# A change to a kernel

A Trainium2 kernel in Tile. Each change is traced through the code before it is run; then its result is given, and at the end why.

## The inputs

From the reference program:

~~~python
D_MODEL = 1024
BATCH = 1
SEQ = 512
DEPTH = 1
CHUNK = 64
N_META = 16
Q_BLOCK = 128
D_MIX = D_MODEL
FOX_HEADS = 8
FOX_HEAD_DIM = 64
FOX_WIDTH = FOX_HEADS * FOX_HEAD_DIM
HG_HEADS = 4
HG_EXPAND = 128
HG_HEAD_V = (D_MIX - FOX_WIDTH) // HG_HEADS
HG_K = HG_HEADS * HG_EXPAND
HG_V = HG_HEADS * HG_HEAD_V
D_FF = -(-8 * D_MODEL // (3 * 256)) * 256
EPS = 1e-6
MASK_VALUE = -1e30
LOG_F_MIN = -30.0
IN_SIZES = (FOX_WIDTH, FOX_WIDTH, FOX_WIDTH, FOX_HEADS, HG_K, HG_K, HG_V, HG_V)
IN_COLS = sum(IN_SIZES)
DEPTH_2 = 2
CONV_WIDTH = 3
D_CONV = D_MODEL
N_RET_HEADS = 4
RET_QK_DIM = 256
RET_V_DIM = 512
D_RET_QK = N_RET_HEADS * RET_QK_DIM
D_RET_V = N_RET_HEADS * RET_V_DIM
ROPE_BASE = 10000.0
RMS_EPS = 1e-6
GN_EPS = 1e-5
D_IN = 4 * D_CONV + 2 * D_RET_QK + 2 * D_RET_V + 2 * D_MODEL
_drawn_inputs = setup_inputs
def setup_inputs(seed=0):
    out = dict(first_inputs(seed))
    for name, value in second_inputs(seed + 1).items():
        if name != "x":
            out[name + "_2"] = value
    return out
def setup_inputs(seed=0):
    import zlib
    import numpy as np
    out = dict(_drawn_inputs(seed))
    spreads = {}
    factors = {'hgrn_norm_w': 2.788, 'conv_b_2': 3.374}
    for name, (base, spread) in spreads.items():
        noise = np.random.default_rng([zlib.crc32(name.encode()), seed]).standard_normal(out[name].shape)
        drawn = base * np.exp(spread * noise) if base else spread * noise
        out[name] = __import__('jax').numpy.asarray(drawn.astype(out[name].dtype))
    for name, factor in factors.items():
        out[name] = (out[name] * factor).astype(out[name].dtype)
    return out
~~~

## The kernel

This version passes the check below. Parts that the changes do not touch are left out, as marked.

~~~python
import numpy as np
import concourse.bass as bass
import concourse.tile as tile
import concourse.bacc as bacc
from concourse import mybir
from concourse.bass_utils import run_bass_kernel_spmd
F32 = mybir.dt.float32
F32R = mybir.dt.float32r
AF = mybir.ActivationFunctionType
ALU = mybir.AluOpType
AX = mybir.AxisListType
DRAM = bass.MemoryType.DRAM
# ... lines 13 to 17 left out
KEEP = 7
FIRST = 144
WARM = 9
PAIRAHEAD = 130
EARLY = 130
FIRSTPAIR = 80
P = 128
NM = 16
NX = 512
# ... lines 27 to 43 stand in the diff
    VEC["_n"] += n
VEC["_n"] = 0
for _n, _c in (("norm_mix", 8), ("norm_ffn", 8), ("norm_final", 8), ("hgn", 1)):
    _vec(_n, _c)
for _l in range(2):
    for _n, _c in (("pre", 8), ("post", 8), ("cw", 24), ("cb", 8), ("gn", 16), ("b", 96)):
        _vec(f"{_n}{_l}", _c)
class Builder:
# ... lines 52 to 55 left out
    def open_common(self, stack):
        tc, nc = self.tc, self.nc
        self.const = stack.enter_context(tc.tile_pool(name="const", bufs=1))
        self.wp = stack.enter_context(tc.tile_pool(name="wp", bufs=1))
        self.tp = stack.enter_context(tc.tile_pool(name="tp", bufs=1))
        self.pp = stack.enter_context(tc.tile_pool(name="pp", bufs=8, space=PSUM))
# ... lines 62 to 70 left out
    def ps(self):
        return self.pp.tile([P, 512], F32, name="ps", tag="ps")
    def start(self, gen):
        c = [gen, 0]
        self.chains.append(c)
# ... lines 76 to 90 left out
    def v(self, name, i):
        a, n = VEC[name]
        if isinstance(i, slice):
# ... lines 94 to 97 left out
    def unit(self, src, pool=None, place=None, ahead=AHEAD):
        nc = self.nc
        cols = src.shape[-1]
        raw = self.wtile("raw")[:, :cols]
        if place:
            hi, lo = (x[:, :cols] for x in place)
        elif pool:
            hi, lo = (pool.tile([P, 1024], F32R, name=f"w{n}", tag=f"w{n}", bufs=KEEP)[:, :cols] for n in ("hi", "lo"))
        else:
            hi, lo = (self.wtile(n)[:, :cols] for n in ("hi", "lo"))
# ... lines 108 to 119 left out
    def split(self, hi, lo, src, eng=None):
        nc = self.nc
        nc.scalar.activation(hi, src, AF.Copy)
        (eng or nc.vector).tensor_tensor(lo, src, hi.bitcast(F32), ALU.subtract)
# ... lines 124 to 129 left out
        ps = self.ps()[:, :n]
        todo = [(hi, lo, off + j * P, kt) for hi, lo, ks, off in units for j, kt in enumerate(ks)]
        for i, (hi, lo, co, kt) in enumerate(todo):
# ... lines 133 to 142 left out
    def fproj(self, src, xs, segs, tick=True):
        hi, lo = self.unit(src)
# ... lines 145 to 148 left out
    def pair(self, sa, sb, pool, first):
        nc = self.nc
        H = 512
        parts = {}
        def split(names, src, hi, lo):
            nc.scalar.activation(hi, src, AF.Copy)
            nc.vector.tensor_tensor(lo, src, hi.bitcast(F32), ALU.subtract)
            for j, name in enumerate(names):
                parts[name] = (hi[:, j * H : j * H + H], lo[:, j * H : j * H + H])
        with self.tc.high_priority(offset=FIRSTPAIR if first else PAIRAHEAD):
# ... lines 159 to 174 left out
            split(("s2", "s3", "s4"), sf, *(pool.tile([P, 6 * HB], F32R, name=f"s{n}", tag=f"s{n}", bufs=2)[:, : 3 * H] for n in "hl"))
            split(("s1", "a22"), rb, *(self.wtile(n)[:, : 2 * H] for n in ("hi", "lo")))
        return parts
    def operands(self, xs, half, n, pool, pace, homes):
# ... lines 179 to 192 left out
        def chain():
            yield pace[0]
            for kt in (0, 2):
                t = pool.tile([P, 6 * HB], F32, name="st", tag="sh", bufs=2)
                b11, b12, b22 = (t[:, 2 * n * j : 2 * n * (j + 1)].rearrange("p (k n) -> p k n", k=2) for j in range(3))
                part = lambda name: (x[:, kt : kt + 2] for x in more[name])
# ... lines 199 to 217 left out
    def seven(self, units, X, n, pool, fourth=None):
# ... lines 219 to 232 left out
        def last(a, c, u, w, sink, part):
# ... lines 234 to 263 left out
    def tokproj(self, xs, w0, us, n):
        ps = self.ps()[:, :n]
        for kt in range(KD):
            hi, lo = us[kt // 4]
            c = (kt % 4) * n
            self.mm3(
                ps,
                (xs[0][:, kt, w0 : w0 + P], xs[1][:, kt, w0 : w0 + P]),
                (hi[:, c : c + n], lo[:, c : c + n]),
                kt == 0,
                kt == KD - 1,
            )
        return ps
    def tokproj2(self, x2, us, n):
        ps = self.ps()[: x2.shape[2], :n]
        for kt in range(KD):
            for w in range(2):
                c = (kt % 4) * n
                self.nc.tensor.matmul(
                    ps, x2[:, kt], us[kt // 4][w][:, c : c + n],
# ... lines 284 to 286 left out
    def metaproj(self, us, n):
        nc = self.nc
        ps = self.tokproj2(self.xm, us, n)
        r = self.tp.tile([P, NX], F32, name="mp", tag="sq", bufs=2)[:NM, :n]
        nc.scalar.activation(r, ps[32 : 32 + NM], AF.Copy)
        nc.vector.tensor_tensor(r, ps[:NM], r, ALU.add)
        return r
    def sqacc(self, acc, src, a, n, first, eng=None, last=False):
        nc = self.nc
        dst = acc[:, a : a + n]
        if first:
            nc.scalar.activation(dst, src, AF.Square)
        else:
            sq = self.tp.tile([P, NX], F32, name="sq", tag="sq", bufs=2)[:, :n]
            nc.scalar.activation(sq, src, AF.Square)
            if last:
                return sq
            (eng or nc.vector).tensor_tensor(dst, dst, sq, ALU.add)
    def stat(self, acc, cols, scale, eps, sq=None):
        nc = self.nc
        st = self.ps()
        k = len(cols)
        m = max(n for _, n in cols)
        for j, (a, n) in enumerate(cols):
            nc.tensor.matmul(st[:n, j : j + 1], acc[:, a : a + n], self.ones, start=True, stop=sq is None)
            if sq is not None:
                a -= cols[0][0]
                nc.tensor.matmul(st[:n, j : j + 1], sq[:, a : a + n], self.ones, start=False, stop=True)
        r = self.tp.tile([P, 8], F32, name="rs", tag="rs", bufs=2)
        nc.vector.tensor_scalar(r[:m, :k], st[:m, :k], scale, eps, ALU.mult, ALU.add)
        r2 = self.tp.tile([P, 8], F32, name="rs2", tag="rs2", bufs=3)
        nc.gpsimd.tensor_tensor(r2[:m, :k], r[:m, :k], self.mhalf[:m, :k], ALU.pow)
        return r2
    def cols(self, a, n):
        m = max(m for m in range(1, P + 1) if n % m == 0)
        return [(a + j * m, m) for j in range(n // m)]
    def spread(self, r2, cols):
        rb = self.ps()
        o = 0
        for j, (a, n) in enumerate(cols):
            self.nc.tensor.matmul(
                rb[:, o : o + n], r2[:n, j : j + 1].to_broadcast([n, P]), self.ident[:n, :n], start=True, stop=True
            )
            o += n
        return rb[:, :o]
    def normed(self, src, g, dst, a, n, rb):
        nc = self.nc
# ... lines 334 to 340 stand in the diff
        yield waits[0]
        cols = self.cols(a, n)
        r = self.stat(acc, cols, 1.0 / 1024, 1e-6, sq)
        yield waits[1]
        self.normed(src, g, dst, a, n, self.spread(r, cols))
    def block1(self, stack):
        tc, nc, d = self.tc, self.nc, self.d
        hp = stack.enter_context(tc.tile_pool(name="h", bufs=1, side="right"))
        h = hp.tile([P, KD, NT], F32, name="h")
        acc = hp.tile([P, NT], F32, name="hacc")
        with tc.tile_pool(name="b1", bufs=1) as b1:
            mixh = tuple(b1.tile([P, 4, NX], F32R, name=f"mixh{s}") for s in "hl")
            fq = b1.tile([P, 4, NX], F32, name="fq")
# ... lines 354 to 360 left out
            for u, s in ((0, 0), (0, 1), (1, 0), (2, 0), (3, 0), (1, 1), (2, 1), (3, 1)):
                a, n = X0H[s]
                if u not in us:
                    us[u] = self.unit(d["w_out"][0, u])
                for f in range(2):
                    self.out_proj(us[u], u, f, mix, h, a, n)
                    i = 2 * u + f
                    sq = self.sqacc(acc, h[:, i, NM + a : NM + a + n], NM + a, n, i == 0, last=i == KD - 1)
                    self.tick()
                    if i == KD - 1:
                        c = self.start(self.norm_chain(acc, sq, h, "norm_ffn", xs, NM + a, n, (1, 2) if s == 0 else (2, 1)))
# ... lines 372 to 374 left out
    def out_proj(self, us, u, f, m, h, a, n):
        ps = self.proj([(*us, range(4), f * 512)], m, a, n)
        hv = h[:, 2 * u + f, NM + a : NM + a + n]
        self.nc.vector.tensor_tensor(hv, ps, hv, ALU.add)
    def mixer(self, b1, h, acc, mixh, fq, fk, lf8):
# ... lines 380 to 383 left out
        xs = tuple(hx.tile([P, KD, NT], F32R, name=f"x{s}") for s in "hl")
        self.xm = hx.tile([P, KD, 48], F32R, name="xm")
        qT, og = h[:, 0:4, :NX], h[:, 4:8, :NX]
        hg = hgs.enter_context(tc.tile_pool(name="hg", bufs=1))
# ... lines 388 to 390 left out
        V = hg.tile([P, 5, 512], F32, name="V")
        M = hg.tile([P, 8, P], F32R, name="M")
# ... lines 393 to 398 left out
        with tc.tile_pool(name="lbp", bufs=1) as lp:
# ... lines 400 to 404 left out
            def split0(a, n, ks):
                for kt in ks:
                    x, g = h0[:, kt, a : a + n], self.v("norm_mix", kt)
                    hi, lo = (x_[:, kt, a : a + n] for x_ in xs)
# ... lines 409 to 411 left out
            zero = self.wtile("hi")[:, :512]
# ... lines 413 to 416 left out
            for k in range(2):
                raw, hi, lo = (self.wtile(n)[:, :1024] for n in ("raw", "hi", "lo"))
# ... lines 419 to 493 left out
        us = ([], [])
# ... lines 495 to 502 left out
        hc = hcs.enter_context(tc.tile_pool(name="hc", bufs=1))
# ... lines 504 to 508 left out
        st = [self.hgrn_step(hc, hd, t, f, omf, V, qT, og, M, Mk, mask, mixh) for hd in range(4) for t in range(5)]
# ... lines 510 to 529 left out
        fx = fxs.enter_context(tc.tile_pool(name="fx", bufs=1, side="right"))
        qk = self.fox_heads(fx)
# ... lines 532 to 534 left out
        Ve = fx.tile([P, 512], F32, name="fVe")
        nc.scalar.activation(Ve, fV[:, 4], AF.Copy)
        for t in range(4):
            src = fV[:, t]
# ... lines 539 to 563 left out
        ps = self.tokproj(xs, WIN1[t], self.vus, 256) if t else self.metaproj(self.vus, 256)
# ... lines 565 to 577 left out
        ps = self.tokproj(xs, WIN1[t], us, 260) if t else self.metaproj(us, 260)
# ... lines 579 to 585 left out
    def hgrn_step(self, hc, hd, t, f, omf, V, qT, og, M, Mk, mask, mixh):
# ... lines 587 to 642 left out
        S, o = self.S, self.ho
# ... lines 644 to 652 left out
            S2 = hc.tile([P, P], F32, name="S", tag="S", bufs=2)
# ... lines 654 to 662 left out
    def hgrn_out(self, o, og, hi, lo):
# ... lines 664 to 667 left out
        cols = self.cols(0, NX)
# ... lines 669 to 686 left out
        nc.scalar.activation(e, e, AF.Ln, bias=1.0)
# ... lines 688 to 740 left out
    def fox(self, qk, mix, fq, fk, fills, Vs, cc):
        tc, nc, d = self.tc, self.nc, self.d
        with tc.tile_pool(name="fh", bufs=1) as fh:
# ... lines 744 to 748 left out
            for i in range(32 + LAG + LAGO):
# ... lines 750 to 752 left out
                if i < 32:
                    if t == 0:
                        nxt = self.fox_head(hd + 1, qk[(hd + 1) % 2], fq, fk, cc) if hd < 7 else iter(())
                    if t == 0:
                        PT = [fh.tile([P, 3, NX], F32R, name=f"PT{s}", tag=f"PT{s}", bufs=2) for s in "hl"]
                        PT.append(fh.tile([P, P], F32, name="PTe", tag="PTe", bufs=2))
# ... lines 759 to 769 left out
    def fox_scores(self, fh, t, qk):
# ... lines 771 to 775 left out
        st = fh.tile([P, 8], F32, name="fst", tag="fst", bufs=6)
        segs = ((0, ext),) if t < 3 else ALL
# ... lines 778 to 797 left out
    def fox_turn(self, t, hd, PT, PM, meta, pt):
# ... lines 799 to 809 left out
        src = px[:, : k * P].rearrange("p (i n) -> p i n", n=P)
        hi, lo = (x[:, :k, xw] for x in PT[:2])
# ... lines 812 to 815 left out
    def fox_out(self, hd, PT, PM, mix, Vs):
# ... lines 817 to 829 left out
        hi, lo = (x[hr, hd // 2] for x in mix)
        self.split(hi, lo, po[hr])
    def ffn(self, h, acc, xs, last_chain):
# ... lines 833 to 836 left out
        SPLIT = 4
        hn = NX // 2
        HALF = (slice(NM, NM + hn), slice(NM + hn, NT))
        with tc.tile_pool(name="ff", bufs=1) as ff:
# ... lines 841 to 876 left out
            def down(i, i0, i1):
                us = []
                for a in range(i0, i1, KD):
                    k = min(KD, i1 - a)
                    hi, lo = self.unit(d["w_down"][i, :, a * P : (a + k) * P])
# ... lines 882 to 921 left out
            parts = [(i, X0) for i in range(KD - SPLIT)]
# ... lines 923 to 932 left out
    def final_chain(self, acc, acc2, sq, h, xs, wg, a, n):
        nc = self.nc
        yield 1
        cols = self.cols(a, n)
        k, m = len(cols), cols[0][1]
        st = self.ps()
        for i, x in enumerate((acc, acc2)):
            for j, (c, w) in enumerate(cols):
                o = st[:w, i * k + j : i * k + j + 1]
                nc.tensor.matmul(o, x[:, c : c + w], self.ones, start=True, stop=False)
                nc.tensor.matmul(o, sq[i][:, c - a : c - a + w], self.ones, start=False, stop=True)
        r = self.tp.tile([P, 8], F32, name="rs", tag="rs", bufs=2)
        nc.vector.tensor_scalar(r[:m, :k], st[:m, :k], 1.0 / 1024, 1e-6, ALU.mult, ALU.add)
        nc.vector.tensor_scalar(r[:m, k : 2 * k], st[:m, k : 2 * k], 1.0 / 1024, None, ALU.mult)
        nc.vector.scalar_tensor_tensor(r[:m, k : 2 * k], r[:m, :k], 1e-6, r[:m, k : 2 * k], ALU.mult, ALU.add)
        r2 = self.tp.tile([P, 8], F32, name="rs2", tag="rs2", bufs=3)
        nc.gpsimd.tensor_tensor(r2[:m, : 2 * k], r[:m, : 2 * k], self.mhalf[:m, : 2 * k], ALU.pow)
        yield 1
        both = self.spread(r2[:, k : 2 * k], cols)
        self.normed(h, wg, xs, a, n, both)
        yield 3
        rb = self.spread(r2, cols)
        for kt in range(KD):
            hv = h[:, kt, a : a + n]
            nc.vector.scalar_tensor_tensor(hv, hv, self.v("norm_final", kt), rb, ALU.mult, ALU.mult)
    def norm_chain2(self, acc, src, g, dst, a, n, more=None):
        cols = self.cols(a, n)
        r = self.stat(acc, cols, 1.0 / 1024, 1e-6, more)
        yield 1
        self.normed(src, g, dst, a, n, self.spread(r, cols))
    def layers(self, stack, h, acc, xs):
        tc = self.tc
        ybp = stack.enter_context(tc.tile_pool(name="yb", bufs=1))
        yb = ybp.tile([P, KD, NT], F32, name="yb")
        pools = []
        def pair(side):
            p = tc.tile_pool(name="xp", bufs=1, side=side)
            pools.append(p)
# ... lines 971 to 978 left out
    def layer2(self, l, h, last, acc, yb, xs, other):
        tc, nc, d = self.tc, self.nc, self.d
        w = d[f"w2_{l}"]
        B = lambda i: self.v(f"b{l}", i)
        col = {"c_h": 0, "c_b": 8, "c_c": 16, "c_z": 24, "r_q": 32, "r_k": 40, "r_z": 64, "g_a": 80, "g_b": 88}
# ... lines 984 to 991 stand in the diff
            return self.fproj(w[wu[name] + i], xs, segs, tick), B(col[name] + i)
        yc = other()
        ych, ycl = yc
        t1, t2, hn = (NM - 4, HB + 6, HB - 6) if last else (0, HB, HB)
        HALF = (slice(t1, t1 + hn), slice(t2, t2 + hn))
        all_ = slice(t1, t2 + hn)
        with tc.tile_pool(name=f"dr{l}", bufs=1, space=DRAM) as dr, tc.tile_pool(name=f"sv{l}", bufs=1) as svp:
            rot = {nm: [dr.tile([P, 2, NT], F32, name=f"r{nm}{i}") for i in range(4)] for nm in "qk"}
            zd = [dr.tile([P, NT], F32, name=f"z{i}") for i in range(16)]
            vd = [[dr.tile([P, 512], F32, name=f"v{i}_{t}") for t in range(5)] for i in range(4)]
            gd = {nm: [dr.tile([P, NT], F32, name=f"{nm}{i}") for i in range(KD)] for nm in ("g_a", "g_b", "mix")}
# ... lines 1003 to 1005 left out
            with tc.tile_pool(name=f"cv{l}", bufs=1) as cv:
                room = (lambda: self.tp.tile([P, NT], F32, name="x4", tag="acc", bufs=1), lambda: tile_("y", 1))
                X, prep, prep4 = self.operands(xs, HALF, hn, cv, (3, 5) if last else (2, 3), room)
                tile_ = lambda tag, bufs=2, extra=0: cv.tile([P, NT + extra], F32, name=tag, tag=tag, bufs=bufs)
# ... lines 1010 to 1012 left out
                x2 = []
                vn = [0]
                bvs = cv.tile([P, 512], F32, name="bv", tag="u", bufs=1)
                nv = [0]
                def values(hd, c, ts_, us=None):
                    bv = bvs[:, nv[0] % 2 * 256 : nv[0] % 2 * 256 + 256]
                    nv[0] += 1
                    cc = slice(c * 256, c * 256 + 256)
# ... lines 1021 to 1040 stand in the diff
                        vn[0] += 1
                        nc.vector.scalar_tensor_tensor(
                            v[p], ps[p], 1.0, add[p], ALU.mult, ALU.add, accum_out=sv[p, hd, t, c : c + 1]
                        )
                        nc.sync.dma_start(vd[hd][t][p, cc], v[p])
                def turned(nm, hd, n, src, a):
                    r = rots[n % 2]
                    i = 2 * hd
                    k = src[0].shape[-1]
                    c, s = cs[:, 0, a : a + k], cs[:, 1, a : a + k]
                    for half, (f1, f2, op) in enumerate(((c, s, ALU.subtract), (s, c, ALU.add))):
                        r1, r2 = r[:, half, a : a + k], rt2[:, half, a : a + k]
                        nc.vector.scalar_tensor_tensor(r1, src[0], B(col[f"r_{nm}"] + i), f1, ALU.add, ALU.mult)
                        nc.vector.scalar_tensor_tensor(r2, src[1], B(col[f"r_{nm}"] + i + 1), f2, ALU.add, ALU.mult)
                        nc.gpsimd.tensor_tensor(r1, r1, r2, op)
                    nc.sync.dma_start(rot[nm][hd][:, :, a : a + k], r[:, :, a : a + k])
                def plain_keys(hd):
                    g1, g2 = (fp("r_k", 2 * hd + j, ALL, False)[0] for j in range(2))
# ... lines 1059 to 1070 left out
                def sink(done):
                    o = [tile_("o0"), tile_("o1")]
                    def f(i, h, ps, other):
# ... lines 1074 to 1076 left out
                        elif (i, h) == (0, 1):
                            nc.scalar.activation(dst, ps, AF.Copy)
                        else:
                            nc.vector.tensor_tensor(dst, ps, other, ALU.subtract)
# ... lines 1081 to 1084 left out
                def conv_in(i):
                    def done(cc, ch):
                        u = tile_("u", 1, 2)
                        if not last:
                            nc.vector.memset(u[:, 0:2], 0.0)
                        nc.scalar.activation(cc[:, all_], cc[:, all_], AF.Identity, bias=B(col["c_c"] + i))
# ... lines 1091 to 1095 left out
                def conv_gate(i):
                    def done(cb, cz):
                        y = ys[i]
                        nc.vector.scalar_tensor_tensor(y[:, q0:], cb[:, q0:], B(col["c_b"] + i), y[:, q0:], ALU.add, ALU.mult)
                        nc.scalar.activation(cz[:, q0:], cz[:, q0:], AF.Silu, bias=B(col["c_z"] + i))
                        nc.gpsimd.tensor_tensor(y[:, q0:], y[:, q0:], cz[:, q0:], ALU.mult)
                        self.split(ych[:, i, q0:], ycl[:, i, q0:], y[:, q0:])
                    return sink(done)
                def gates(name, i, func, dst):
                    def done(*o):
                        for j in range(2):
                            nc.scalar.activation(o[j][:, q0:], o[j][:, q0:], func, bias=B(col[name] + i + j))
                            nc.sync.dma_start(dst[i + j][:, q0:], o[j][:, q0:])
                    return sink(done)
                def rope(nm, hd, n):
                    return sink(lambda *o: turned(nm, hd, n, [x[:, q0:] for x in o], q0))
                def pairs():
                    turn = [(nm, hd) for hd in range(4) for nm in ("q" if last else "kq")]
                    for i in range(KD):
                        if i < len(turn):
                            nm, hd = turn[i]
                            u = wu[f"r_{nm}"] + 2 * hd
                            yield w[u], w[u + 1], rope(nm, hd, i)
# ... lines 1119 to 1122 left out
                        nm, j = ("g_a", "g_b")[i // 4], i % 4 * 2
                        u = wu[nm] + j
                        yield w[u], w[u + 1], gates(nm, j, AF.Sigmoid, gd[nm])
                enter = self.enter
                early = ((0, 0), (0, 1), (1, 0), (1, 1))
                t1_, t2_ = (cv.tile([P, 6 * HB], F32R, name="e", tag="sh", bufs=2) for _ in range(2))
                t3_ = cv.tile([P, 6 * HB], F32R, name="e", tag="sl", bufs=2)
                t4_ = cv.tile([P, 1536], F32R, name="e", tag="sf", bufs=1)
                m = {k: [x.rearrange("p k n -> p (k n)") for x in X[k]] for k in ("n5", "n6", "m7")}
                places = ((None, None), (m["n5"], m["n6"]), (m["m7"], (t2_, t4_)), ((t1_, t3_), None))
# ... lines 1133 to 1143 stand in the diff
                if last:
                    for hd in range(4):
                        plain_keys(hd)
                self.finish(prep)
                self.seven(pairs(), X, hn, cv, prep4)
# ... lines 1149 to 1165 stand in the diff
                        self.tiles = tiles
                    def __getitem__(self, ix):
                        return self.tiles[ix[1]][:, ix[2]]
                rr3 = tuple(Rows([qk[nm][k][:, j] for nm in "qk" for j in range(2)]) for k in range(2))
                tmp = lambda: rl.tile([P, NT], F32, name="t1", tag="t1", bufs=3)
                def load_qk(hd):
                    for nm in "kq":
                        s = q0 if nm == "q" else 0
                        for half in range(2):
                            t = tmp()
# ... lines 1176 to 1195 stand in the diff
                        z = rt.tile([P, NT], F32, name="z", tag="z", bufs=4)
                        nc.sync.dma_start(z[:, q0:], zd[4 * hd + j][:, q0:])
                        zs[hd].append(z)
                def load_g(i):
                    if i < KD:
                        gas[i] = rt.tile([P, NT], F32, name="ga", tag="ga", bufs=2)
# ... lines 1202 to 1205 left out
                def conv_steps(i):
                    load_g(i + 1)
                    m = rt.tile([P, NT], F32, name="mt", tag="mt", bufs=1)
                    for ps, a, n in self.fproj(d[f"wc{l}"][i], yc, OUT if i < 3 else OUTH):
                        nc.vector.tensor_tensor(m[:, a : a + n], ps, gas[i][:, a : a + n], ALU.mult)
                        yield
                    if i < KD - 1:
                        nc.sync.dma_start(gd["mix"][i][:, q0:], m[:, q0:])
# ... lines 1214 to 1262 stand in the diff
                    return self.start(spread(oacc, 2 if last or hd == 0 else 1))
                def spread(oacc, wait):
                    yield wait
                    cols = [self.cols(a, n) for a, n in OUT]
                    r = self.stat(oacc, sum(cols, []), 1.0 / 512, 1e-5)
                    yield 1
                    k = 0
                    for (a, n), c in zip(OUT, cols):
                        nc.vector.tensor_copy(rs[:, a : a + n], self.spread(r[:, k : k + len(c)], c))
                        k += len(c)
                def gated(hd):
                    for j in range(4):
                        z = zs[hd][j]
                        nc.vector.scalar_tensor_tensor(
                            o[:, j, q0:], o[:, j, q0:], self.v(f"gn{l}", 4 * hd + j), rs[:, q0:], ALU.mult, ALU.mult
                        )
                        (nc.vector if j % 2 else nc.gpsimd).tensor_tensor(z[:, q0:], z[:, q0:], o[:, j, q0:], ALU.mult)
                    for j in range(4):
                        self.split(*(x[:, j, q0:] for x in (rr3 if hd == 3 else rr)), zs[hd][j][:, q0:])
                def load(nm, i, t):
                    nc.sync.dma_start(t[:, q0:], gd[nm][i][:, q0:])
                    return t
                def retout(hd, us):
                    for u in us:
                        hi, lo = self.unit(d[f"wr{l}"][hd, u])
                        for f in range(2):
                            i = 2 * u + f
                            y = yb[:, i, q0:]
                            if hd == 2:
                                g = load("g_b", i, tmp())
                                m = load("mix", i, tmp()) if i < KD - 1 else None
                            elif hd == 3:
                                g = load("g_b", i, rt.tile([P, NT], F32, name="z", tag="z", bufs=4))
                                t = tmp()
                            for a, n in OUT if i < KD - 1 else OUTH:
                                ps = self.proj([(hi, lo, range(4), f * 512)], rr3 if hd == 3 else rr, a, n)
                                dst = yb[:, i, a : a + n]
                                if hd == 0:
                                    nc.scalar.activation(dst, ps, AF.Copy)
                                elif hd < 3:
                                    nc.vector.tensor_tensor(dst, ps, dst, ALU.add)
                                else:
                                    nc.vector.tensor_tensor(t[:, a : a + n], ps, g[:, a : a + n], ALU.mult)
                                    nc.vector.tensor_tensor(dst, dst, t[:, a : a + n], ALU.add)
                                    if i == KD - 1:
                                        self.split(xh[:, i, a : a + n], xl[:, i, a : a + n], dst)
# ... lines 1309 to 1313 left out
                            elif hd == 3 and i < KD - 1:
                                self.split(xh[:, i, q0:], xl[:, i, q0:], y)
# ... lines 1316 to 1329 left out
                half = conv_steps(4)
                next(half)
# ... lines 1332 to 1336 left out
                for _ in half:
# ... lines 1338 to 1353 left out
        pacc = self.tp.tile([P, NT], F32, name="pacc", tag="acc", bufs=1)
        with self.tc.tile_pool(name=f"wo{l}", bufs=1) as wo:
            us = {}
            parts = [(i, s) for i in range(KD - KEEP) for s in OUTH]
            parts += [(i, s) for s in OUTH for i in range(KD - KEEP, KD)]
            for i, (a, n) in parts:
# ... lines 1360 to 1362 left out
                sq = self.sqacc(pacc, ps, a, n, i == 0, last=i == KD - 1)
                nc.scalar.activation(yb[:, i, a : a + n], ps, AF.Copy, scale=self.v(f"post{l}", i))
                self.tick()
                if i == KD - 1:
                    self.enter = self.start(self.post_chain(h, f"pre{l + 1}", last, acc, pacc, sq, yb, yc, a, n))
        return yc
    def post_chain(self, h, g, last, acc, pacc, sq, yb, nxt, a, n):
        nc, d = self.nc, self.d
        yield 1
        tail = last and a + n == NT
        cols = self.cols(a, n)
        idle = self.ps() if tail else None
        def busy(k):
            for _ in range(k if tail else 0):
                nc.tensor.matmul(idle[:, :NX // 2], nxt[0][:, 0, NM : NM + P], nxt[0][:, 0, NM : NM + NX // 2], start=True, stop=True)
        busy(3)
        r = self.stat(pacc, cols, 1.0 / 1024, 1e-6, sq)
        busy(8)
# ... lines 1381 to 1387 stand in the diff
            y, hv = yb[:, i : i + k, a : a + n], h[:, i : i + k, a : a + n]
            eng.tensor_tensor(y, y, x.rearrange("p (o t) -> p o t", o=1).to_broadcast([P, k, n]), ALU.mult)
            eng.tensor_tensor(hv, hv, y, ALU.add)
            if last:
                (nc.scalar if tail and i in (2, 5, 7) else nc.sync).dma_start(d["out"][:, i : i + k, a - NM : a - NM + n], hv)
# ... lines 1393 to 1395 left out
        if not last:
# ... lines 1397 to 1401 left out
def cols(v):
    return np.asarray(v).reshape(-1, P).T
def pack2(i, arrays, l):
    w = np.asarray(i["w_in_2"])[l]
    arrays[f"w2_{l}"] = np.concatenate([ftiles(w[:, : 48 * P]), ftiles(w[:, 64 * P :])])
    wv = w[:, 48 * P : 64 * P].reshape(2, 4, P, 4, 2, 256)
    arrays[f"wv{l}"] = wv.transpose(3, 4, 0, 2, 1, 5).reshape(4, 2, 2, P, 1024)
    arrays[f"bv{l}"] = np.asarray(i["b_in_2"])[l, 48 * P : 64 * P].reshape(4, 512)
    wr = np.asarray(i["w_ret_out_2"])[l].reshape(4, 4, P, 4, 2, P)
    arrays[f"wr{l}"] = wr.transpose(0, 3, 2, 4, 1, 5).reshape(4, 4, P, 1024)
    arrays[f"wc{l}"] = ftiles(np.asarray(i["w_conv_out_2"])[l])
    arrays[f"wo{l}"] = ftiles(np.asarray(i["w_o_2"])[l])
# ... lines 1414 to 1416 left out
def pack1(i, arrays):
    w = np.asarray(i["w_in"])[0]
# ... lines 1419 to 1424 left out
    wo = np.asarray(i["w_out"])[0].reshape(2, 4, P, 4, 2, P)
    arrays["w_out"] = wo.transpose(0, 3, 2, 4, 1, 5).reshape(2, 4, P, 1024)
    arrays["w_gate"] = ftiles(np.asarray(i["w_ffn_gate"])[0])
    arrays["w_up"] = ftiles(np.asarray(i["w_ffn_up"])[0])
    arrays["w_down"] = ftiles(np.asarray(i["w_ffn_down"])[0])
    arrays["lb_raw"] = cols(i["hgrn_lb_raw"][0])
    arrays["f_bias"] = np.asarray(i["fox_f_bias"])
    tok = np.concatenate([np.asarray(i["meta"]), np.asarray(i["x"])[0]])
    arrays["h0"] = tok.T.reshape(KD, P, NT).transpose(1, 0, 2)
    arrays["meta2"] = np.asarray(i["meta_2"]).T.reshape(KD, P, NM).transpose(1, 0, 2)
def packvec(i):
    out = [cols(i["norm_mix_w"][0]), cols(i["norm_ffn_w"][0]), cols(i["norm_final_w"]), cols(i["hgrn_norm_w"][0])]
    for l in range(2):
        out += [cols(i["pre_norm_g_2"][l]), cols(i["post_norm_g_2"][l]), cols(i["conv_w_2"][l]), cols(i["conv_b_2"][l]),
                cols(i["ret_gn_g_2"][l]), cols(i["b_in_2"][l])]
    return np.concatenate(out, axis=1)
def tables():
    f = np.float32
    a = {"ident": np.eye(P, dtype=f)}
    inv = f(10000.0) ** (-np.arange(P, dtype=f) / f(P))
    ang = np.arange(NT, dtype=f)[None, :] * inv.astype(f)[:, None]
# ... lines 1446 to 1458 stand in the diff
    M, mask = np.zeros((P, 8, P), f), np.zeros((P, 8, P), f)
    for l in range(7):
        c = 64 >> l
        bd = t // c * c
        M[:, l] = np.where((t // c) % 2 == 1, (j >= bd) & (j <= t), (j > t) & (j < bd + c))
# ... lines 1464 to 1468 left out
    a["mask"] = np.concatenate([mask[:, l][:, odd[l]] for l in range(6)] + [mask[:, 7], mask[:, 6][:, odd[6]]], axis=1)
    a["Mk"] = (j > t).astype(f)
    a["neg"] = np.where(t <= j, 0.0, -1e30).astype(f)
    a["sel"] = (t[:, None] % 32 == np.arange(8)).astype(f)
    return a
def program(tc, d):
    from contextlib import ExitStack
    with ExitStack() as st:
        b = Builder(tc, d)
        b.open_common(st)
        h, acc, xs = b.block1(st)
        b.layers(st, h, acc, xs)
def kernel(**i):
# ... lines 1482 to 1486 left out
    arrays = {f"in_{k}": np.ascontiguousarray(v) for k, v in arrays.items()}
    nc = bacc.Bacc("TRN2", target_bir_lowering=False, num_devices=1, dynamic_dma_scratch_size=1024)
    d = {k[3:]: nc.dram_tensor(k, v.shape, mybir.dt.from_np(v.dtype), kind="ExternalInput").ap() for k, v in arrays.items()}
    d["out"] = nc.dram_tensor("out", (P, KD, NX), F32, kind="ExternalOutput").ap()
# ... lines 1491 to 1493 left out
    return r.results[0]["out"].transpose(2, 1, 0).reshape(1, NX, 1024)
~~~

## The check

Each version is built for the chip and then run in the instruction-level simulator with its race detector on. The run must end, and the outputs must be finite and agree with the reference within bounds. A version can fail by a data race, a semaphore race, a deadlock, NaN or inf, wrong values, a read of memory that it has not written, or a refusal by the build. The simulator fills memory that was never written with NaN and refuses most reads of bytes that still belong to an earlier tile. Tile gives a tile its slot at its first write; tiles of one tag take their slots in the order in which the code first writes them, while other ready work may be reordered; a deadlock over slots is found when the kernel is built.

## Change 1, to the kernel above

~~~diff
--- before.py
+++ after.py
@@ -27,17 +27,16 @@
 NT = NM + NX
 HB = NT // 2
 KD = 8
-GLOB = (0, 80, 208, 336, 464)
-NROW = (80, 128, 128, 128, 64)
-WIN = (0, 80, 208, 336, 400)
-PO = (0, 0, 0, 0, 64)
+GLOB = (0, 16, 144, 272, 400)
+NROW = (16, 128, 128, 128, 128)
 WIN1 = (0, 16, 144, 272, 400)
 ROW1 = (16, 128, 128, 128, 128)
-ALL = ((0, HB), (HB, HB))
+HF = 272
+ALL = ((0, HF), (HF, NT - HF))
 XT = ((NM, NX),)
-XTH = ((NM, HB - NM), (HB, HB))
+XTH = ((NM, HF - NM), (HF, NT - HF))
 X0 = ((0, NX),)
-X0H = ((0, HB - NM), (HB - NM, HB))
+X0H = ((0, HF - NM), (HF - NM, NT - HF))
 VEC = {}
 def _vec(name, n):
     VEC[name] = (VEC["_n"], n)
@@ -334,7 +333,7 @@
         if isinstance(g, str):
             g = self.v(g, slice(0, KD))
         for kt in range(KD):
-            t = self.tp.tile([P, HB], F32, name="nt", tag="nt", bufs=3)[:, :n]
+            t = self.tp.tile([P, HF], F32, name="nt", tag="nt", bufs=3)[:, :n]
             nc.vector.scalar_tensor_tensor(t, src[:, kt, a : a + n], g[:, kt : kt + 1], rb, ALU.mult, ALU.mult)
             self.split(dst[0][:, kt, a : a + n], dst[1][:, kt, a : a + n], t, nc.gpsimd if kt % 3 else nc.vector)
     def norm_chain(self, acc, sq, src, g, dst, a, n, waits):
@@ -984,8 +983,6 @@
         wu = {"c_h": 0, "c_b": 8, "c_c": 16, "c_z": 24, "r_q": 32, "r_k": 40, "r_z": 48, "g_a": 64, "g_b": 72}
         q0 = NM if last else 0
         OUT = XT if last else ALL
-        OUTC = ((NM - 2, HB - NM + 2 + 8), (HB + 8, HB - 8)) if last else ALL
-        OUTA = XT if last else ((0, 208), (208, 320))
         OUTH = XTH if last else ALL
         xh, xl = xs
         def fp(name, i, segs, tick=True):
@@ -1021,20 +1018,18 @@
                     nc.sync.dma_start(bv, d[f"bv{l}"][hd : hd + 1, cc].to_broadcast([P, 256]))
                     us = us or [self.unit(d[f"wv{l}"][hd, c, k]) for k in range(2)]
                     for t in ts_:
-                        p = slice(PO[t], P)
+                        p = slice(0, NROW[t])
                         add = bv
-                        if t < 4:
-                            ps = self.tokproj(xs, WIN[t], us, 256)
+                        if t:
+                            ps = self.tokproj(xs, GLOB[t], us, 256)
                         else:
                             if not x2:
-                                x2.append(cv.tile([P, KD, P], F32R, name="x2", tag="sl", bufs=2))
-                                for j in range(2):
-                                    nc.scalar.activation(
-                                        x2[0][:, :, 64 * j : 64 * j + 64], xs[1 - j][:, :, GLOB[t] :].bitcast(F32), AF.Copy
-                                    )
+                                x2.append(cv.tile([P, KD, 48], F32R, name="x2", tag="sl", bufs=2))
+                                nc.scalar.activation(x2[0][:, :, :32], xs[0][:, :, :32].bitcast(F32), AF.Copy)
+                                nc.scalar.activation(x2[0][:, :, 32:], xs[1][:, :, :NM].bitcast(F32), AF.Copy)
                             ps = self.tokproj2(x2[0], us, 256)
                             add = cv.tile([P, 512], F32, name="va", tag="o1", bufs=2)[:, 256:]
-                            nc.scalar.activation(add[p], ps[:64], AF.Copy)
+                            nc.scalar.activation(add[p], ps[32 : 32 + NM], AF.Copy)
                             nc.gpsimd.tensor_tensor(add[p], add[p], bv[p], ALU.add)
                         self.tick()
                         v = cv.tile([P, 512], F32, name="vp", tag=("o0", "o1")[vn[0] % 2], bufs=2)[:, :256]
@@ -1133,11 +1128,11 @@
                 us = []
                 for (hd, c), pl in zip(early, places):
                     us.append([self.unit(d[f"wv{l}"][hd, c, k], place=pl[k], ahead=EARLY) for k in range(2)])
-                    values(hd, c, (0, 1), us[-1])
+                    values(hd, c, (1, 2, 0), us[-1])
                 self.finish(enter)
                 nc.sync.dma_start(cs, d["cs"])
                 for k in (0, 3, 2, 1):
-                    values(*early[k], (2, 3, 4), us[k])
+                    values(*early[k], (3, 4), us[k])
                 prep = self.start(prep)
                 for hd, c in ((2, 0), (2, 1), (3, 0), (3, 1)):
                     values(hd, c, range(5))
@@ -1149,17 +1144,23 @@
             with tc.tile_pool(name=f"rt{l}", bufs=1) as rt, tc.tile_pool(name=f"rl{l}", bufs=1) as rl:
                 rt.tile([P, 296], F32, name="gap")
                 qk = {nm: tuple(rt.tile([P, 2, NT], F32R, name=f"{nm}{s}") for s in "hl") for nm in "qk"}
-                end = {nm: rt.tile([P, 2, 64], F32, name=f"{nm}end") for nm in "qk"}
                 V = tuple(rt.tile([P, 4, 512], F32R, name=f"V{s}") for s in "hl")
-                Ve = rt.tile([P, 512], F32, name="Ve")
+                V0 = rt.tile([P, 512], F32R, name="V0")
                 o = rt.tile([P, 4, NT], F32, name="o")
-                se = rt.tile([P, 64], F32, name="se")
                 rs = rt.tile([P, NT], F32, name="rsb")
                 D0 = rt.tile([P, NT], F32, name="D0")
-                D1 = rt.tile([P, 448], F32, name="D1")
+                D1 = rt.tile([P, 512], F32, name="D1")
                 S = tuple(x[:, 0:4].rearrange("p k n -> p (k n)") for x in xs)
                 rr = tuple(x[:, 4:8] for x in xs)
-                SOFF = (0, 528, 976, 1296, 1488)
+                SOFF = (0, 528, 1040, 1424, 1680)
+                nc.vector.memset(S[0][:80, :NT].bitcast(F32), 0.0)
+                nc.vector.memset(V0[:80].bitcast(F32), 0.0)
+                def stack(x, src, parts, **kw):
+                    for r, part in zip((0, 32, 64), parts):
+                        if part == "hi":
+                            nc.scalar.activation(x[r : r + NM], src, AF.Identity if kw else AF.Copy, **kw)
+                    r = 32 * parts.index("lo")
+                    return x[r : r + NM], x[:NM].bitcast(F32)
                 zs, gas = {}, {}
                 class Rows:
                     def __init__(self, tiles):
@@ -1176,20 +1177,21 @@
                             with tc.high_priority(offset=0 if hd else EARLY):
                                 nc.sync.dma_start(t[:, s:], rot[nm][hd][:, half, s:])
                             self.split(qk[nm][0][:, half, s:], qk[nm][1][:, half, s:], t[:, s:])
-                            nc.scalar.activation(end[nm][:, half], t[:, GLOB[4] :], AF.Copy)
-                    nc.sync.dma_start(D0, d["D0"][hd])
+                    nc.sync.dma_start(D0[:NM], d["D0"][hd])
                     nc.sync.dma_start(D1, d["D1"][hd])
                 def load_v(hd):
                     for t in range(5):
-                        p = slice(PO[t], P)
+                        p = slice(0, NROW[t])
                         v = tmp()[:, :512]
                         nc.sync.dma_start(v[p], vd[hd][t][p])
                         m = mv[p, hd, t : t + 1]
-                        if t == 4:
-                            nc.scalar.activation(Ve[p], v[p], AF.Identity, bias=m)
-                            continue
-                        nc.scalar.activation(V[0][p, t], v[p], AF.Identity, bias=m)
-                        nc.vector.scalar_tensor_tensor(V[1][p, t], v[p], m, V[0][p, t].bitcast(F32), ALU.add, ALU.subtract)
+                        if t == 0:
+                            lo, hi = stack(V0, v[p], ("hi", "lo", "hi"), bias=m)
+                        else:
+                            hi, lo = (x[:, t - 1] for x in V)
+                            nc.scalar.activation(hi, v, AF.Identity, bias=m)
+                            hi = hi.bitcast(F32)
+                        nc.vector.scalar_tensor_tensor(lo, v[p], m, hi, ALU.add, ALU.subtract)
                 def load_z(hd):
                     zs[hd] = []
                     for j in range(4):
@@ -1214,49 +1216,45 @@
                     else:
                         nc.vector.tensor_tensor(yb[:, i, q0:], yb[:, i, q0:], m[:, q0:], ALU.add)
                 def scores(hd):
-                    for t in range(5):
-                        for a, n in OUT if t == 0 else ((GLOB[t], NT - GLOB[t]),):
-                            ps = self.ps()
+                    for t in (1, 2, 3, 4, 0):
+                        for a, n in ((GLOB[t], NT - GLOB[t]),) if t else OUT:
+                            p = slice(0, NROW[t])
+                            w = slice(GLOB[t], GLOB[t] + NROW[t])
+                            ps = self.ps()[p, :n]
                             for kt in range(2):
-                                if t == 4:
-                                    nc.tensor.matmul(ps[PO[t] :, :n], end["k"][:, kt], end["q"][:, kt], start=kt == 0, stop=kt == 1)
-                                    continue
                                 self.mm3(
-                                    ps[:, :n],
-                                    (qk["k"][0][:, kt, WIN[t] : WIN[t] + P], qk["k"][1][:, kt, WIN[t] : WIN[t] + P]),
+                                    ps,
+                                    (qk["k"][0][:, kt, w], qk["k"][1][:, kt, w]),
                                     (qk["q"][0][:, kt, a : a + n], qk["q"][1][:, kt, a : a + n]),
                                     kt == 0,
                                     kt == 1,
                                 )
-                            p = slice(PO[t], PO[t] + NROW[t])
-                            dd = D0[:80, a : a + n] if t == 0 else D1[64:, 64:128] if t == 4 else D1[:, :n]
                             o0 = SOFF[t] + a - GLOB[t]
-                            if t == 4:
-                                nc.vector.tensor_tensor(se[p], ps[p, :n], dd, ALU.mult)
-                                continue
-                            st = tmp()
-                            nc.vector.tensor_tensor(st[p, :n], ps[p, :n], dd, ALU.mult)
-                            self.split(S[0][p, o0 : o0 + n], S[1][p, o0 : o0 + n], st[p, :n])
+                            st = tmp()[p, :n]
+                            nc.vector.tensor_tensor(st, ps, D1[:, :n] if t else D0[p, a : a + n], ALU.mult)
+                            if t:
+                                self.split(S[0][:, o0 : o0 + n], S[1][:, o0 : o0 + n], st)
+                            else:
+                                lo, hi = stack(S[0][:, o0 : o0 + n], st, ("hi", "hi", "lo"))
+                                nc.vector.tensor_tensor(lo, st, hi, ALU.subtract)
                 def attend(hd):
                     oacc = self.tp.tile([P, NT], F32, name="oacc", tag="acc", bufs=1)
                     for j in range(4):
-                        for a, n in OUTA:
+                        for a, n in OUT:
                             ps = self.ps()[:, :n]
-                            ts_ = [t for t in range(5) if GLOB[t] < a + n]
-                            for i, t in enumerate(ts_):
+                            fj = slice(j * P, j * P + P)
+                            nc.tensor.matmul(ps, V0[:80, fj], S[0][:80, a : a + n], start=True, stop=False)
+                            ts_ = [t for t in range(1, 5) if GLOB[t] < a + n]
+                            for t in ts_:
                                 s0 = max(a, GLOB[t])
                                 m = a + n - s0
-                                p = slice(PO[t], PO[t] + NROW[t])
                                 so = SOFF[t] + s0 - GLOB[t]
-                                if t == 4:
-                                    nc.tensor.matmul(ps[:, s0 - a :], Ve[p, j * P : j * P + P], se[p], start=False, stop=True)
-                                    continue
                                 self.mm3(
                                     ps[:, s0 - a :],
-                                    (V[0][p, t, j * P : j * P + P], V[1][p, t, j * P : j * P + P]),
-                                    (S[0][p, so : so + m], S[1][p, so : so + m]),
-                                    i == 0,
-                                    i == len(ts_) - 1,
+                                    (V[0][:, t - 1, fj], V[1][:, t - 1, fj]),
+                                    (S[0][:, so : so + m], S[1][:, so : so + m]),
+                                    False,
+                                    t == ts_[-1],
                                 )
                             nc.scalar.activation(o[:, j, a : a + n], ps, AF.Copy)
                             self.sqacc(oacc, o[:, j, a : a + n], a, n, j == 0)
@@ -1381,7 +1379,7 @@
         yield 1
         rb = self.spread(r, cols)
         if tail:
-            rs = self.tp.tile([P, HB], F32, name="rbs", tag="nt", bufs=3)[:, :n]
+            rs = self.tp.tile([P, HF], F32, name="rbs", tag="nt", bufs=3)[:, :n]
             nc.scalar.activation(rs, rb, AF.Copy)
         for i, k in ((0, 2), (2, 2), (4, 1), (5, 1), (6, 1), (7, 1)) if tail else ((0, 2), (2, 2), (4, 2), (6, 2)):
             eng, x = (nc.gpsimd, rs) if tail and i >= KD - 2 else (nc.vector, rb)
@@ -1446,13 +1444,13 @@
     a["cs"] = np.stack([np.cos(ang), np.sin(ang)], axis=1).astype(f)
     tok = np.arange(NT)
     chunk = np.where(tok < NM, 0, 1 + (tok - NM) // 64)
-    D0 = np.zeros((4, P, NT)); D1 = np.zeros((4, P, 448))
+    D0 = np.zeros((4, NM, NT)); D1 = np.zeros((4, P, NX))
     for h in range(4):
         g = 1.0 - 2.0 ** (-5.0 - h)
         diff = tok[None, :] - tok[:, None]
         full = np.where(chunk[None, :] >= chunk[:, None], g ** np.abs(diff), 0.0) / 16.0
-        D0[h, :80] = full[:80]
-        D1[h] = full[80:208, 80:]
+        D0[h] = full[:NM]
+        D1[h] = full[NM : NM + P, NM:]
     a["D0"], a["D1"] = D0.astype(f), D1.astype(f)
     t = np.arange(P)
     j = t[:, None]
~~~

### Trace

1. The hunks, in order.
   - Constants: `GLOB`, `NROW` become 16 + 4×128 tokens. `WIN` and `PO` go. `HF = 272` replaces `HB` (264) in `ALL`, `XTH`, `X0H`.
   - `normed`: tag "nt" widens to `HF`.
   - `layer2`: `OUTC`, `OUTA` go.
   - `values`: token tile 0 becomes the 16-row one, with `x2` as [P, 8, 48] in tag "sl".
   - Early order: (1, 2, 0), then (3, 4).
   - Pool `rt`: `end`, `Ve`, `se` go, `V0` arrives, `D1` widens, `SOFF` changes, two memsets and `stack` are added.
   - `load_qk`, `load_v`, `scores`, `attend` are rewritten for a stacked 80-row tile 0.
   - `post_chain`: "rbs" widens to `HF`.
   - `tables`: D0 is [4, 16, 528], D1 is [4, 128, 512].

2. Segments. NT = 528, so `ALL` = ((0, 272), (272, 256)), `XTH` = ((16, 256), (272, 256)) and `X0H` = ((0, 256), (256, 256)). All tokens are covered once. The widest "nt" slice is 272 and the tile is now 272 wide. This closes.

3. Does the first-half chain supply enough for the early `values`? It writes tokens up to 272. Tile 1 reads 16..143, tile 2 reads 144..271, and `x2` reads 0..31. All lie below 272. The `HALF` slices still use HB: the first ends at 264 (not last) or 12 + 258 = 270 (last), also below 272. Closed by `HF = 272`.

4. `x2`. Columns 0..31 take xs[0] tokens 0..31 and columns 32..47 take xs[1] tokens 0..15, so all 48 are written. `tokproj2` returns `ps[:48]`. Rows 0..15 hold the high part and rows 32..47 the low part. `add[p]` gets `ps[32 : 32 + NM]` plus `bv[p]`, and the accumulation reads `ps[p]` with p = 0..15. The start partition 32 is a quadrant start. Values are right.

5. Slots of tag "sl". `x2` is now first written in the first early call, before `t3_`, which is written by the unit placed for the fourth early pair. With bufs=2 both fit. `t3_` is last read at k = 3 in `for k in (0, 3, 2, 1)`, and `prep` starts after that loop. Hence the second slot is free for `pair`, while `x2` lives until the last `values`. No cycle appears in the printed lines.

6. `va` in tag "o1" and `vp` in "o0"/"o1": `va` is consumed by the same `scalar_tensor_tensor` that writes `vp`, and two slots of "o1" hold both. The previous `vp` leaves by DMA. This closes.

7. Space in `rt`: removed are `end` 2×512, `Ve` 2048 and `se` 256 bytes per partition; added are `V0` 2048 and `D1` 256. It shrinks. "nt" grows by 3×32 bytes. This closes.

8. `SOFF` against S, 4×528 = 2112 columns. Tile 0 takes 0..527, tile 1 takes 528..1039, tile 2 takes 1040..1423, tile 3 takes 1424..1679 and tile 4 takes 1680..1807. There is no overlap.

9. The stacked operand. For `V0`, `("hi", "lo", "hi")` puts high at 0 and 64 and low at 32. For S, `("hi", "hi", "lo")` puts low at 64. The 80-row product is VhSh + VlSh + VhSl. Are gap rows 16..31 and 48..63 written? `memset(S[0][:80, :NT]...)` and `memset(V0[:80]...)` cover them, and later writes touch only the three 16-row groups. S aliases kt 0..3 of xs; after attend of hd 3 it may be overwritten, since no later `attend` reads it. The unpack order `lo, hi = stack(...)` matches its return. The inputs of each subtract start at partition 0, so there is no split-quadrant input pair.

10. Does the memset through `.bitcast(F32)` meet a builder check on F32R operands? The Trainium skill does not say, and no printed line decides it.

11. `D1`: row i is token 16 + i, and for tile 2 both axes shift by 128, two 64-token chunks, so the decay is the same. `D0[:NM]` is loaded and only `D0[p, ...]` with p = 0..15 is read. In `attend` at (0, 272), `V0` starts all 272 columns, then tile 1 adds from column 16 and tile 2 from 144 with stop. `ps` in `scores` is at most 512 wide, one bank. This closes.

12. The row sums: `sv[p, hd, t, c : c + 1]` now has tile 0 on 16 rows. How `mv` is formed from `sv`, and whether unwritten rows are cleared, is left out. Omitted lines also decide whether a removed name is still used.

13. `self.cols` under the new lengths. For 264 the largest divisor up to 128 is 88, three columns. For 272 = 16×17 it is 68, four columns. For 256 it is 128, two columns. Single-segment callers (`norm_chain`, `post_chain`, `final_chain`) get equal lengths within one call and k at most 4, so `m` equals every column's height. Those close.

14. One printed caller joins segments: `cols = [self.cols(a, n) for a, n in OUT]` with `self.stat(oacc, sum(cols, []), 1.0 / 512, 1e-5)`. In layer 0, `last` is false, so `OUT = ALL`. Formerly the list was six columns of 88. Now it is (0,68), (68,68), (136,68), (204,68), (272,128), (400,128). Does `stat` cope with mixed heights? k = 6 fits the 8-wide tile, and m = max = 128. The matmuls write `st[:n, j : j + 1]`: columns 0..3 get partitions 0..67, columns 4..5 get partitions 0..127. Then
   `nc.vector.tensor_scalar(r[:m, :k], st[:m, :k], ...)`
   reads partitions 0..127 of columns 0..5.

15. Who writes partitions 68..127 of columns 0..3 of this `st`? It is a fresh `self.ps()`, and no other instruction writes it before the read. The PSUM page of the Trainium skill states that a matmul sets written bits for whole 32-partition quadrants but leaves data on inactive partitions untouched, so rows 68..95 gain no data and rows 96..127 gain neither. The pool rotates 8 banks and has long been in use, so 60×4 words belong to earlier tiles.

16. Would the garbage reach the result? `spread` uses `r2[:n, j : j + 1]` with n = 68 for those columns, so the stale lanes would be discarded. They also pass through `ALU.pow` with exponent tile `mhalf`, where a negative stale value could give NaN. But the read itself comes first, and the simulator refuses most reads of bytes that belong to an earlier tile. Layer 1 uses `XT`, four columns of 128, and is not affected.

17. Weighing. The stacked operand, the tables and the slots hold. The fault in `stat` is met in layer 0 at head 0 on every schedule, since no ordering supplies the missing rows. NaN in unused lanes would rank after it, and the left-out lines of steps 10 and 12 are only possibilities. The forecast is a refused read of unwritten or stale PSUM at `st[:m, :k]`.

Verdict before the run: it reads memory that it has not written, or goes out of bounds (chance of passing: 10 in 100).

### Result

The version read memory that it had not written, or went out of bounds.

~~~text
RuntimeError: Attempt to read data for psum tensor ps_15042 (id: 562) accessed memory that's potentially conflicting with
  - ps_14891 (line 71, 
~~~

## Trying a fix

Steps 14 and 15 found it: the message's `ps_15042`, from the `ps` tile of line 71, likely is `st`, and `ps_14891` the bank's earlier tile; the message is cut there. The repair gives the joined `stat` call in `spread` columns of one height.

~~~diff
--- before.py
+++ after.py
@@ -1262,9 +1262,10 @@
                 def spread(oacc, wait):
                     yield wait
-                    cols = [self.cols(a, n) for a, n in OUT]
+                    segs = OUT if last else ((0, HB), (HB, HB))
+                    cols = [self.cols(a, n) for a, n in segs]
                     r = self.stat(oacc, sum(cols, []), 1.0 / 512, 1e-5)
                     yield 1
                     k = 0
-                    for (a, n), c in zip(OUT, cols):
+                    for (a, n), c in zip(segs, cols):
                         nc.vector.tensor_copy(rs[:, a : a + n], self.spread(r[:, k : k + len(c)], c))
                         k += len(c)
~~~

With halves of 264 the layer 0 list is six columns of 88, so `stat` reads exactly the 88 rows that its matmuls wrote; layer 1 keeps four of 128. `attend` fills all of `oacc` before the chain starts, so a column may cross 272, and `rs` is still covered once. No tile grows. What remains is a second fault behind the first, in the stacked operand or in left-out lines such as those that form `mv`. Chance of passing: 82 in 100.

The patched version passed the check.

The run confirms that with six columns of 88 the refused read is gone and nothing behind it fails; the patched version was not run on a chip. The patch cures the fault, since `stat` now reads only rows that its matmuls wrote. It gives up `OUT`'s cut at 272 for this statistic alone. Another place to mend is `stat`, with one `tensor_scalar` and one `pow` per column height.

## Why change 1 failed

The deciding rule is the check's: most reads of bytes that still belong to an earlier tile are refused, this one among them, whether or not the value is used later. Before the change both halves of `ALL` were 264, so the six joined columns were all 88 high and `m` named no unwritten row.

On a chip (not run) only the checker objects: `spread` takes `r2[:n, j : j + 1]`, so stale lanes 68 to 127 never reach `rs`, even if `pow` yields NaN there.

The trace in hindsight. Steps 14 and 15 decided it, with the right columns, heights and unwritten rows, and they hold; step 16 rightly found the stale lanes discarded.

The pass of the patched version settles step 10 for the build and simulator (the bitcast memset is accepted), and step 12 (`sv` rows, removed names). Steps 3 and 5 closed partly on left-out lines: the first `enter` chain and the bodies of `pair` and `operands`. The NaN of step 16 in unused lanes is not a second fault in the patched version, where the columns joined in one `stat` call are of equal height: 88 in layer 0, 128 in layer 1.

To carry over. When a change replaces equal segments by unequal ones, compute the column heights for every caller that joins segments, and compare the rows each matmul writes with the common `max` height that the next instruction reads.
